# A change to a kernel

A Trainium2 kernel in Tile. Each change is traced through the code before it is run; then its result is given, and at the end why.

## The inputs

From the reference program:

~~~python
D_MODEL = 1024
BATCH = 1
SEQ = 256
DEPTH = 2
HEAD_DIM = 64
N_HEADS_A = D_MODEL // (2 * HEAD_DIM)
N_HEADS_B = D_MODEL // (2 * HEAD_DIM)
N_KV_B = N_HEADS_B // 4
N_HEADS_C = D_MODEL // HEAD_DIM
WINDOW_B = 128
DILATION_PAIRS = ((128, 1), (512, 4), (2048, 16))
BLOCK = 128
D_FF = 4 * D_MODEL
EPS = 1e-6
EVEN_IN_WIDTH = 3 * N_HEADS_A * HEAD_DIM + N_HEADS_B * HEAD_DIM + 2 * N_KV_B * HEAD_DIM
EVEN_MIX_WIDTH = (N_HEADS_A + N_HEADS_B) * HEAD_DIM
ODD_IN_WIDTH = 3 * N_HEADS_C * HEAD_DIM + N_HEADS_C
ODD_MIX_WIDTH = N_HEADS_C * HEAD_DIM
N_MIXERS = 2
N_ML_LAYERS = (DEPTH + 1) // 2
N_NSA_LAYERS = DEPTH // 2
RMS_EPS = 1e-6
LN_EPS = 1e-6
NEG_INF = -1e30
ML_INNER = 2 * D_MODEL
ML_HEADS = 4
ML_DH = ML_INNER // ML_HEADS
ML_CONV = 4
ML_QKV_BLK = 4
ML_NBLK = ML_INNER // ML_QKV_BLK
ML_CHUNK = 64
NSA_HEADS = 16
NSA_GROUPS = 4
NSA_HPG = NSA_HEADS // NSA_GROUPS
NSA_DK = 64
NSA_DV = 64
NSA_INNER = NSA_HEADS * NSA_DV
ROPE_DIM = NSA_DK // 4
CMP_BLOCK = 32
def setup_inputs(seed=0):
    out = dict(first_inputs(seed))
    for name, value in second_inputs(seed + 1).items():
        if name != "x":
            out[name + "_2"] = value
    return out
def setup_inputs(seed=0):
    import zlib
    import numpy as np
    out = dict(_drawn_inputs(seed))
    spreads = {}
    factors = {'g_mix': 3.781,
     'a_q_gain': 8.0,
     'a_k_gain': 8.0,
     'b_q_gain': 8.0,
     'b_k_gain': 8.0,
     'c_q_gain': 8.0,
     'c_k_gain': 8.0,
     'ml_norm_2': 3.593,
     'ml_conv_b_2': 3.734,
     'ml_ln_w_2': 8.0,
     'ml_skip_2': 8.0,
     'nsa_norm_2': 8.0,
     'nsa_b_gate_2': 29.739,
     'nsa_cmp_pe_2': 8.0,
     'final_norm_2': 25.84,
     'b_sinks': 38.913}
    for name, (base, spread) in spreads.items():
        noise = np.random.default_rng([zlib.crc32(name.encode()), seed]).standard_normal(out[name].shape)
        drawn = base * np.exp(spread * noise) if base else spread * noise
        out[name] = __import__('jax').numpy.asarray(drawn.astype(out[name].dtype))
    for name, factor in factors.items():
        out[name] = (out[name] * factor).astype(out[name].dtype)
    return out
~~~

## The kernel

This version passes the check below. Parts that the changes do not touch are left out, as marked.

~~~python
from contextlib import ExitStack
import numpy as np
import concourse.bass as bass
import concourse.tile as tile
from concourse import mybir
F32 = mybir.dt.float32
F32R = mybir.dt.float32r
I32 = mybir.dt.int32
AF = mybir.ActivationFunctionType
ALU = mybir.AluOpType
AX = mybir.AxisListType
PE = mybir.EngineType.PE
P = 128
T = 256
KT = 8
EPS = 1e-6
# ... lines 17 to 23 stand in the diff
PSUM = dict(s=2, t=2, o=1)
class Cols:
    def __init__(self, **widths):
        self.at, n = {}, 0
        for k, w in widths.items():
            self.at[k] = (n, w)
            n += w
        self.n = n
    def __call__(self, t, k):
        o, w = self.at[k]
        return t[:, o:o + w]
    def fill(self, arrays):
        out = np.zeros((P, self.n), np.float32)
        for k, a in arrays.items():
            o, w = self.at[k]
            a = np.asarray(a, np.float32).reshape(a.shape[0], -1)
            assert a.shape[1] == w, (k, a.shape, w)
            out[:a.shape[0], o:o + w] = a
        return out
VEC = Cols(g=48, hg=6, sink=8, bf=1, cw=64, cb=16, lnw=16, skip=16, bif=8, bg=48, pe=32)
CST = Cols(ident=128, causal=256, mlmask=256, gmask=32, gsum=8, cc=32, ss=32, cmp=30, any=2, rmask=8,
           sel=16)
MLW = Cols(wq=64, wk=64, wv=64, wqr=256, wif=1536)
class Builder:
    def __init__(self, tc, aps):
        self.tc, self.nc, self.d = tc, tc.nc, aps
# ... lines 50 to 55 stand in the diff
        with self.tc.tile_pool(name="warm", bufs=1) as pool:
            z = pool.tile([P, 512], F32, name="zero", tag="zero")
            nc.vector.memset(z, 0.0)
            ps = self.pa.tile([P, 512], F32, name="t", tag="t", bufs=PSUM["t"])
            for i in range(WARM):
                nc.tensor.matmul(ps, z[:, :P], z, start=i == 0, stop=i == WARM - 1)
        for c in range(2):
            w, hi, lo = self.chunk_tiles()
# ... lines 64 to 71 left out
            self.ready.append((hi, lo))
# ... lines 73 to 77 left out
    def cut(self, w, hi, lo, s):
        self.nc.scalar.activation(hi[:, s], w[:, s], AF.Copy)
        self.nc.vector.tensor_tensor(lo[:, s], w[:, s], hi[:, s].bitcast(F32), op=ALU.subtract)
    def prepare(self):
# ... lines 82 to 86 left out
        if self.chunk_no in RAW:
            self.ready.append(w)
        else:
            for s in (slice(0, 1024), slice(1024, 2048)):
                self.cut(w, hi, lo, s)
            self.ready.append((hi, lo))
        self.chunk_no += 1
    def chunk(self):
        while len(self.ready) <= AHEAD and self.chunk_no < self.chunks:
            self.prepare()
        return self.ready.pop(0)
    def split(self, hi, lo, src):
        self.nc.scalar.activation(hi, src, AF.Copy)
        self.nc.vector.tensor_tensor(lo, src, hi.bitcast(F32), op=ALU.subtract)
    def gemm_tok(self, n=512, spare=False):
        nc = self.nc
        if spare:
            ps = [self.pa.tile([P, 512], F32, name="s", tag="s", bufs=PSUM["s"]) for _ in range(2)]
        else:
            ps = [self.pg.tile([P, 512], F32, name="g", tag="g") for _ in range(2)]
        per = 2048 // n
        for c in range(KT // per):
            hi, lo = self.chunk()
            for k in range(per):
                kt = c * per + k
                sl = slice(k * n, k * n + n)
                for b in range(2):
                    xh = self.xh[:, kt, b * P:(b + 1) * P]
                    xl = self.xl[:, kt, b * P:(b + 1) * P]
                    nc.tensor.matmul(ps[b][:, :n], xh, hi[:, sl], start=kt == 0, stop=False)
                    nc.tensor.matmul(ps[b][:, :n], xh, lo[:, sl], start=False, stop=False)
                    nc.tensor.matmul(ps[b][:, :n], xl, hi[:, sl], start=False, stop=kt == KT - 1)
        return [p[:, :n] for p in ps]
    def gemm_small(self, hi, lo, n):
        nc = self.nc
        o = self.pg.tile([P, 512], F32, name="g", tag="g")[:n, :T]
        for kt in range(KT):
            nc.tensor.matmul(o, hi[:, kt], self.xh[:, kt], start=kt == 0, stop=False)
            nc.tensor.matmul(o, hi[:, kt], self.xl[:, kt], start=False, stop=False)
            nc.tensor.matmul(o, lo[:, kt], self.xh[:, kt], start=False, stop=kt == KT - 1)
        return o
    def bank(self):
        return {"ps": self.pg.tile([P, 2, T], F32, name="g", tag="g"), "new": True}
    def bank_add(self, bank, w, blk, acts, last):
        nc = self.nc
        hi, lo = w
        for i, (ah, al) in enumerate(acts):
            for j in range(2):
                s = slice((blk + 2 * i + j) * P, (blk + 2 * i + j + 1) * P)
                o = bank["ps"][:, j]
                nc.tensor.matmul(o, hi[:, s], ah, start=bank["new"], stop=False)
# ... lines 138 to 151 stand in the diff
        t = self.small.tile([P, n], F32, name="rs_t", tag=f"rs_t{n}", bufs=2)
        nc.vector.tensor_scalar(t.bitcast(I32), v.bitcast(I32), 1, None, op0=ALU.logical_shift_right)
        nc.vector.tensor_scalar(y.bitcast(I32), t.bitcast(I32), -1.0, float(0x5F3759DF),
                                op0=ALU.mult, op1=ALU.add)
        for c in (3.0, 12.0, 768.0):
            if n > 2:
                nc.vector.tensor_tensor(t, y, y, op=ALU.mult)
                nc.vector.tensor_tensor(t, t, v, op=ALU.mult)
# ... lines 160 to 163 left out
            nc.vector.scalar_tensor_tensor(y, t, c, y, op0=ALU.subtract, op1=ALU.mult)
        nc.vector.tensor_scalar(y, y, -1.0 / 8192.0, None, op0=ALU.mult)
    def norm_tile(self, kt, gi):
        nc = self.nc
        x = self.xT[:, kt]
        g = VEC(self.vec, "g")[:, gi * KT + kt:gi * KT + kt + 1]
        nc.scalar.activation(self.xh[:, kt], x, AF.Copy, scale=g)
        nc.vector.scalar_tensor_tensor(self.xl[:, kt], x, g, self.xh[:, kt].bitcast(F32),
                                       op0=ALU.mult, op1=ALU.subtract)
    def norm_square(self, kt):
# ... lines 174 to 178 left out
        else:
            sq = self.small.tile([P, T], F32, name="sq", tag="sq", bufs=2)
            nc.scalar.activation(sq, x, AF.Square)
            nc.vector.tensor_tensor(self.acc, self.acc, sq, op=ALU.add)
    def norm_end(self, kind, tag="t"):
        nc = self.nc
        ps = self.pa.tile([P, 512], F32, name=tag, tag=tag, bufs=PSUM[tag])
# ... lines 186 to 189 left out
        nc.vector.tensor_scalar(v, ps[:, :2], 1.0 / 1024.0, EPS, op0=ALU.mult, op1=ALU.add)
# ... lines 191 to 195 left out
    def rstd_row(self, scale=1.0):
        nc = self.nc
        ps = self.pa.tile([P, 512], F32, name="t", tag="t", bufs=PSUM["t"])
        for b in range(2):
            nc.tensor.matmul(ps[:, b * P:(b + 1) * P], self.rstd[:, b:b + 1].to_broadcast([P, P]),
                             self.ident, start=True, stop=True)
        row = self.small.tile([P, T], F32, name="row", tag="row", bufs=2)
        nc.scalar.activation(row, ps[:, :T], AF.Copy, scale=scale)
        return row
    def residual(self, n0, ps, gi, row=None, last=True):
        nc = self.nc
        x = self.xT[:, n0:n0 + 2]
        if row is not None:
            t = self.small.tile([P, 2, T], F32, name="res", tag="res", bufs=1)
            nc.vector.tensor_tensor(t, ps, row.unsqueeze(1).to_broadcast([P, 2, T]), op=ALU.mult)
            ps = t
        nc.vector.tensor_tensor(x, ps, x, op=ALU.add)
        if not last:
            return
        for kt in (n0, n0 + 1):
            if gi is not None:
# ... lines 217 to 231 stand in the diff
            hh = pool.tile([P, 32, T], F32R, name="hh", tag="hh", bufs=1)
            hl = pool.tile([P, 32, T], F32R, name="hl", tag="hl", bufs=1)
            for n in range(16):
                ps = self.gemm_feat()
                r = pool.tile([P, 2, T], F32, name="relu", tag="relu")
                s = pool.tile([P, 2, T], F32, name="rsq", tag="rsq")
                nc.scalar.activation(r, ps, AF.Relu)
                nc.vector.tensor_tensor(s, r, r, op=ALU.mult)
                self.split(hh[:, 2 * n:2 * n + 2], hl[:, 2 * n:2 * n + 2], s)
# ... lines 241 to 244 left out
            for n in range(4):
                b = self.bank()
                for c in range(4):
                    acts = [(hh[:, 8 * c + k], hl[:, 8 * c + k]) for k in range(8)]
                    self.bank_add(b, self.chunk(), 0, acts, c == 3)
                self.residual(2 * n, b["ps"], gi_next, row)
    def tok_evac(self, pool, ps, tag, sq=None, width=512, bufs=1):
        nc = self.nc
        t = pool.tile([P, 2, width], F32, name=tag, tag=tag, bufs=bufs)
        for b in range(2):
            nc.scalar.activation(t[:, b], ps[b], AF.Copy, scale=self.rstd[:, b:b + 1])
            if sq is not None:
                ss, nh = sq
                s = pool.tile([P, width], F32, name="hsq", tag="hsq", bufs=2)
                nc.scalar.activation(s[:, :nh * 64], ps[b][:, :nh * 64], AF.Square, scale=self.rstd[:, b:b + 1])
                nc.vector.tensor_reduce(ss[:, b], s[:, :nh * 64].rearrange("p (h d) -> p h d", d=64),
                                        axis=AX.X, op=ALU.add)
        return t
    def head_norm(self, pool, ss, tiles):
# ... lines 264 to 267 left out
        nc.vector.tensor_scalar(v, ss.rearrange("p b h -> p (b h)"), 1.0 / 64.0, EPS, op0=ALU.mult, op1=ALU.add)
        self.rsqrt(r.rearrange("p b h -> p (b h)"), v)
        h0 = 0
        for t, nh in tiles:
            for b in range(2):
                x = t[:, b, :nh * 64].rearrange("p (h d) -> p h d", d=64)
                nc.vector.tensor_tensor(x, x, r[:, b, h0:h0 + nh].unsqueeze(2).to_broadcast([P, nh, 64]),
                                        op=ALU.mult)
            h0 += nh
    def transposed(self, t, c0, n):
        nc = self.nc
        ps = self.pa.tile([P, 2, T], F32, name="t", tag="t", bufs=PSUM["t"])
        for i in range(n):
            for b in range(2):
                nc.tensor.transpose(ps[:, i, b * P:(b + 1) * P], t[:, b, c0 + i * P:c0 + (i + 1) * P], self.ident)
        return ps[:, :n]
    def to_feat(self, dst, t, c0, scale=None):
        ps = self.transposed(t, c0, dst.shape[1])
        self.nc.scalar.activation(dst, ps, AF.Copy, scale=1.0 if scale is None else scale)
    def stack_queries(self, dst, t, c0):
        nc = self.nc
        ps = self.transposed(t, c0, dst.shape[1])
        for e in range(2):
            own, other = slice(64 * e, 64 * e + 64), slice(64 - 64 * e, 128 - 64 * e)
            nc.scalar.activation(dst[own, :, e], ps[own], AF.Copy)
            nc.vector.tensor_tensor(dst[other, :, e], ps[own], dst[own, :, e].bitcast(F32), op=ALU.subtract)
    def stack_keys(self, dst, t, c0, scale):
        nc = self.nc
        ps = self.transposed(t, c0, dst.shape[1])
        for e in range(2):
            own = slice(64 * e, 64 * e + 64)
            sc = scale if isinstance(scale, float) else scale[own]
            for o in (e, 1 - e):
                nc.scalar.activation(dst[64 * o:64 * o + 64, :, e, o], ps[own], AF.Copy, scale=sc)
            for o in range(2):
                nc.vector.scalar_tensor_tensor(dst[64 - 64 * o:128 - 64 * o, :, e, o], ps[own], sc,
                                               dst[own, :, e, e].bitcast(F32), op0=ALU.mult, op1=ALU.subtract)
    def softmax(self, pool, srcs, table, gate=None, nsink=None, sink=None):
        nc = self.nc
        n = len(srcs)
        Ls = [pool.tile([P, 384], F32, name="L", tag="L", bufs=4) for _ in srcs]
# ... lines 309 to 312 left out
        for i, b, c, tb in blocks:
            nc.vector.tensor_tensor_reduce(Ls[i][:, c], srcs[i][b], table[:, tb], op0=ALU.add, op1=ALU.min, scale=-1.0,
                                           scalar=BIG if nsink is None else nsink, accum_out=nm[:, b, i:i + 1])
        for i, b, c, tb in blocks:
            nc.scalar.activation(Ls[i][:, c], Ls[i][:, c], AF.Exp, bias=nm[:, b, i:i + 1], scale=-1.0,
                                 accum_out=den[:, b, i:i + 1])
        if sink is not None:
            es = pool.tile([P, 2, 1], F32, name="es", tag="es", bufs=4)
            nc.scalar.activation(es, nm, AF.Exp, bias=sink, scale=1.0)
            nc.vector.tensor_tensor(den, den, es, op=ALU.add)
        inv = pool.tile([P, 2, n], F32, name="inv", tag="inv", bufs=4)
        nc.vector.reciprocal(inv, den)
        if gate is not None:
            nc.vector.tensor_tensor(inv, inv, gate, op=ALU.mult)
        for i, b, c, tb in blocks:
            if gate is not None and b:
                nc.scalar.activation(Ls[i][:, c], Ls[i][:, c], AF.Copy, scale=inv[:, b, i:i + 1])
# ... lines 330 to 332 left out
    def weights_T(self, pool, L):
        nc = self.nc
        ps = self.pa.tile([P, 512], F32, name="t", tag="t", bufs=PSUM["t"])
        for i in range(3):
            nc.tensor.transpose(ps[:, i * P:(i + 1) * P], L[:, i * P:(i + 1) * P], self.ident)
# ... lines 338 to 340 left out
    def scores(self, q, ks, extra=None):
        nc = self.nc
        s = self.pa.tile([P, 512], F32, name="s", tag="s", bufs=PSUM["s"])
        for c, t0, w in ((0, 0, P), (P, P, 2 * P)):
            for i, k in enumerate(ks):
                nc.tensor.matmul(s[:, c:c + w], q[:, t0:t0 + P], k[:, :w], start=c == 0 and i == 0,
                                 stop=extra is None and c > 0 and i == len(ks) - 1)
        if extra is not None:
# ... lines 349 to 354 left out
    def causal_heads(self, pool, qk, v, vcol, tables, yh, yl, npair, extra=None, sinks=None):
        def weights(h):
# ... lines 357 to 360 left out
            if sinks is not None:
# ... lines 362 to 364 left out
        for p in range(npair):
            o = self.pa.tile([P, 512], F32, name="o", tag="o", bufs=PSUM["o"])
            for e in range(2):
                h = 2 * p + e
                if h + LEAD < 2 * npair:
                    ahead.append(weights(h + LEAD))
                pt = self.weights_T(pool, ahead.pop(0))
                self.pv(o, 64 * e, pt, v, vcol(p, e), True, True)
            self.split(yh[:, p], yl[:, p], o[:, :T])
    def layer0(self):
        nc, tc = self.nc, self.tc
        hg = VEC(self.vec, "hg")
        with tc.tile_pool(name="l0", bufs=2) as pool:
# ... lines 378 to 383 left out
            sink = VEC(self.vec, "sink")
# ... lines 385 to 387 left out
            yh = pool.tile([P, 8, T], F32R, name="yh", tag="yh", bufs=1)
            yl = pool.tile([P, 8, T], F32R, name="yl", tag="yl", bufs=1)
# ... lines 390 to 419 left out
            self.out_proj([(yh[:, i], yl[:, i]) for i in range(4, 8)], True, 1)
    def layer1(self):
        nc, tc = self.nc, self.tc
        hg = VEC(self.vec, "hg")
        with tc.tile_pool(name="l1", bufs=2) as pool:
            wf = pool.tile([P, KT, 16], F32, name="wf", tag="wf", bufs=1)
            nc.gpsimd.dma_start(out=wf, in_=self.d["wf"])
            wfh = pool.tile([P, KT, 16], F32R, name="wfh", tag="wfh", bufs=1)
            wfl = pool.tile([P, KT, 16], F32R, name="wfl", tag="wfl", bufs=1)
            self.split(wfh, wfl, wf)
            gk = pool.tile([P, 1], F32, name="gk1", tag="gk1", bufs=1)
            nc.vector.scalar_tensor_tensor(gk, hg[:, 4:5], 0.125, hg[:, 5:6], op0=ALU.mult, op1=ALU.mult)
            yh = pool.tile([P, 8, T], F32R, name="yh", tag="yh", bufs=1)
            yl = pool.tile([P, 8, T], F32R, name="yl", tag="yl", bufs=1)
            negc = pool.tile([48, 384], F32R, name="negc", tag="negc", bufs=1)
            nc.vector.memset(negc.bitcast(F32), 0.0)
            causal = CST(self.cst, "causal")
            def forget():
# ... lines 438 to 440 left out
                a = pool.tile([16, T], F32, name="fa", tag="fa", bufs=1)
                nc.vector.tensor_tensor(f, o, row[:16], op=ALU.mult)
                nc.vector.tensor_scalar(f, f, VEC(self.vec, "bf")[:16], None, op0=ALU.add)
                self.log_sigmoid(f, a)
                one = pool.tile([16, T], F32, name="fone", tag="fone", bufs=1)
                nc.vector.memset(one, 1.0)
                c = pool.tile([16, T], F32, name="fc", tag="fc", bufs=1)
                nc.vector.tensor_tensor_scan(c, one, f, 0.0, op0=ALU.mult, op1=ALU.add)
                for a, w in ((0, P), (P, T)):
                    nc.scalar.activation(negc[:16, a:a + w], c[:, :w], AF.Copy, scale=-1.0)
                    nc.vector.scalar_tensor_tensor(negc[32:48, a:a + w], c[:, :w], -1.0, negc[:16, a:a + w].bitcast(F32),
                                                   op0=ALU.mult, op1=ALU.subtract)
            def extra(h0):
                return lambda h: (self.selr[:, h0 + h:h0 + h + 1].to_broadcast([48, P]), negc)
            for g in range(2):
# ... lines 456 to 466 left out
                for p in (0, 2):
                    qst.append(pool.tile([P, 2, 2, T], F32R, name="qst", tag=f"qst{p}", bufs=1))
                    self.stack_queries(qst[-1], q, p * P)
                    kst.append(pool.tile([P, 2, 2, 2, T], F32R, name="kst", tag=f"kst{p}", bufs=1))
                    self.stack_keys(kst[-1], k, p * P, gk)
                self.causal_heads(pool, lambda p, e: (qst[p // 2][:, p % 2, e],
                                                      [kst[p // 2][:, p % 2, e, o] for o in range(2)]), v,
                                  lambda p, e: (2 * p + e) * 64, lambda h: causal,
                                  yh[:, 4 * g:], yl[:, 4 * g:], 4, extra=extra(8 * g))
            self.out_proj([(yh[:, i], yl[:, i]) for i in range(4)], False)
            self.out_proj([(yh[:, i], yl[:, i]) for i in range(4, 8)], True, 3)
    def log_sigmoid(self, f, a):
        nc = self.nc
        nc.vector.scalar_tensor_tensor(a, f, -1.0, f, op0=ALU.mult, op1=ALU.min)
        nc.scalar.activation(a, a, AF.Exp)
        nc.scalar.activation(a, a, AF.Ln, bias=1.0)
        nc.vector.scalar_tensor_tensor(f, f, 0.0, a, op0=ALU.min, op1=ALU.subtract)
    def mlstm_fold(self):
        nc, tc = self.nc, self.tc
        with tc.tile_pool(name="mlw", bufs=1) as tmp:
# ... lines 487 to 491 left out
            for s, nm in enumerate(("wq", "wk", "wv")):
                w = MLW(mlw, nm).rearrange("p (x i) -> p (x i)", i=4)
                tv = t.rearrange("p (xi c) -> p xi c", c=8)
                nc.vector.tensor_tensor(tv, w.unsqueeze(2).to_broadcast([P, 64, 8]),
                                        wif[:, s].rearrange("p x i c -> p (x i) c"), op=ALU.mult)
                dst = (self.W8[:, 0], w3, self.W8[:, 1])[s]
                nc.vector.tensor_reduce(dst, t.rearrange("p (x i c) -> p x c i", i=4, c=8),
                                        axis=AX.X, op=ALU.add)
            nc.vector.tensor_tensor(self.W8[:, 0], self.W8[:, 0], w3, op=ALU.add)
            tv = t[:, :256].rearrange("p (xi j) -> p xi j", j=4)
            nc.vector.tensor_tensor(tv, MLW(mlw, "wk").unsqueeze(2).to_broadcast([P, 64, 4]),
                                    MLW(mlw, "wqr").rearrange("p (xi j) -> p xi j", j=4), op=ALU.mult)
            nc.vector.tensor_reduce(self.G, t[:, :256].rearrange("p (x i j) -> p x j i", i=4, j=4),
                                    axis=AX.X, op=ALU.add)
    def mlstm(self):
        nc, tc = self.nc, self.tc
        vec, cst = self.vec, self.cst
        G, W8 = self.G, self.W8
        with tc.tile_pool(name="ml", bufs=2) as pool:
            cw = pool.tile([P, 64], F32, name="cw", tag="cw", bufs=1)
            cb = pool.tile([P, 16], F32, name="cb", tag="cb", bufs=1)
            nc.vector.tensor_scalar(cw, VEC(vec, "cw"), 0.5, None, op0=ALU.mult)
            nc.vector.tensor_scalar(cb, VEC(vec, "cb"), 0.5, None, op0=ALU.mult)
# ... lines 515 to 519 left out
            gps = self.pa.tile([P, T], F32, name="o", tag="o", bufs=PSUM["o"])
            gsb = pool.tile([P, T], F32, name="gsb", tag="gsb", bufs=1)
            nc.vector.memset(gsb, 0.0)
            def z_tiles(n, ps=None):
                ps = self.gemm_feat() if ps is None else ps
                z = zs[:, 2 * n:2 * n + 2]
                nc.vector.tensor_tensor(z, ps, row2.unsqueeze(1).to_broadcast([P, 2, T]), op=ALU.mult)
                u = pool.tile([P, 2, T], F32, name="zu", tag="zu", bufs=1)
                nc.scalar.activation(u, z, AF.Tanh)
                nc.vector.scalar_tensor_tensor(z.rearrange("p j t -> p (j t)"), u.rearrange("p j t -> p (j t)"), 1.0,
                                               z.rearrange("p j t -> p (j t)"), op0=ALU.add, op1=ALU.mult)
            def x_tiles(n, ps):
                xi = pool.tile([P, 2, T + 3], F32, name="xi", tag="xi", bufs=2)
                nc.vector.memset(xi[:, :, :3], 0.0)
                nc.vector.tensor_tensor(xi[:, :, 3:], ps, row.unsqueeze(1).to_broadcast([P, 2, T]), op=ALU.mult)
# ... lines 535 to 539 left out
                for j in range(2):
                    f = 2 * n + j
                    nc.scalar.activation(c[:, j], xi[:, j, 3:], AF.Identity, scale=cwv[:, f, 3:4], bias=cb[:, f:f + 1])
                for k in range(3):
                    for j in range(2):
                        nc.vector.scalar_tensor_tensor(c[:, j], xi[:, j, k:k + T], cwv[:, 2 * n + j, k:k + 1], c[:, j],
                                                       op0=ALU.mult, op1=ALU.add)
                nc.scalar.activation(uf, cf, AF.Tanh)
                nc.vector.scalar_tensor_tensor(xc[:, 2 * n:2 * n + 2].rearrange("p j t -> p (j t)"), uf, 1.0, cf,
                                               op0=ALU.add, op1=ALU.mult)
                def products():
                    vps = self.pa.tile([P, 2, T], F32, name="s", tag="s", bufs=PSUM["s"])
# ... lines 552 to 555 left out
                    for i in range(4):
                        f = 2 * n + i // 2
                        src = xi[:, i // 2, 3:] if i % 2 else xc[:, f]
                        nc.tensor.matmul(gps[32 * i:32 * i + 8], W8[:, i % 2, f], src, start=n == 0, stop=n == 7)
                    nc.scalar.activation(v[:, :, 2 * n * P:(2 * n + 2) * P], vps, AF.Copy)
# ... lines 561 to 567 left out
            order = [n for m in range(4) for n in (2 * m, 2 * m + 1, None)]
            with tc.manual_schedule(engines={PE}):
                between = {i: {} for i in range(14)}
                between[1][2] = [lambda: self.norm_end("rsqrt")]
                between[2][1] = [factor]
                ps = []
                for i, n in enumerate(order):
                    ps.append((n, self.gemm_feat(between[i])))
                    if i < 2:
                        continue
                    for n, p in ps:
# ... lines 579 to 629 stand in the diff
                        f = 4 * h + 2 * n + j
                        bd = pool.tile([P, P], F32, name="bd", tag="bd", bufs=2)
                        nc.vector.tensor_tensor(bd.rearrange("p (m i) -> p m i", i=4),
                                                CST(cst, "gmask").unsqueeze(2).to_broadcast([P, 32, 4]),
# ... lines 634 to 639 stand in the diff
                w = pool.tile([P, 384], F32, name="mw", tag="mw", bufs=2)
                nc.vector.scalar_tensor_tensor(w[:, :T], mp[:, :T], ec[:, 0, h:h + 1], mlm,
                                               op0=ALU.subtract, op1=ALU.max)
# ... lines 643 to 648 stand in the diff
                for k in range(4):
# ... lines 650 to 655 stand in the diff
                ag = pool.tile([P, 2, 2], F32, name="lag", tag="lag", bufs=2)
                for b in range(2):
                    tag = "so"[b]
                    np_ = self.pa.tile([P, 512], F32, name=tag, tag=tag, bufs=PSUM[tag])
                    for s in range(b + 1):
                        pw = w[:, b * P:(b + 1) * P] if s == 0 else w[:, T:]
                        nc.tensor.matmul(np_, pw, v[:, s, h * 512:(h + 1) * 512], start=s == 0, stop=s == b)
                    for s in range(b + 1):
# ... lines 664 to 667 left out
                    nps.append(np_)
# ... lines 669 to 671 left out
                nc.vector.tensor_tensor(st[:, 0], st[:, 0], floor[:, :, h], op=ALU.max)
                nc.vector.reciprocal(st[:, 1], st[:, 0])
                nc.vector.tensor_tensor(st[:, 2], st[:, 1], st[:, 1], op=ALU.mult)
                nc.vector.tensor_tensor(st[:, 3], st[:, 2], ag[:, :, 1], op=ALU.mult)
                nc.vector.tensor_scalar(st[:, 3], st[:, 3], EPS, None, op0=ALU.add)
                self.rsqrt(st[:, 4], st[:, 3])
                nc.vector.tensor_tensor(st[:, 4], st[:, 4], st[:, 1], op=ALU.mult)
                nc.vector.scalar_tensor_tensor(st[:, 5], ag[:, :, 0], -1.0, st[:, 4], op0=ALU.mult, op1=ALU.mult)
                hn = []
                for b in range(2):
# ... lines 682 to 687 stand in the diff
                        f = 4 * h + 2 * n + j
                        for b in range(2):
                            nc.tensor.transpose(tp[:, j, b * P:(b + 1) * P],
                                                hn[b][:, (2 * n + j) * P:(2 * n + j + 1) * P], self.ident)
# ... lines 692 to 710 stand in the diff
        with tc.tile_pool(name="nsa", bufs=2) as pool, ExitStack() as stack:
            tmp = stack.enter_context(tc.tile_pool(name="cmp", bufs=1))
            wgr = tmp.tile([P, KT * 48 + 256], F32, name="wgr", tag="wgr", bufs=1)
            nc.gpsimd.dma_start(out=wgr, in_=self.d["wg"])
            w2 = wgr[:, KT * 48:].rearrange("p (s c) -> p s c", s=2)
            wgh = tmp.tile([P, KT, 48], F32R, name="wgh", tag="wgh", bufs=1)
            wgl = tmp.tile([P, KT, 48], F32R, name="wgl", tag="wgl", bufs=1)
            self.split(wgh, wgl, wgr[:, :KT * 48].rearrange("p (k c) -> p k c", k=KT))
            cc = CST(cst, "cc").rearrange("p (b c) -> p b c", b=2)
            sn = CST(cst, "ss").rearrange("p (b c) -> p b c", b=2)
            def rope(dst, src, nh, b):
# ... lines 722 to 725 left out
                nc.vector.tensor_tensor(a[:, :nh], s3[:, :, :16], cc[:, b].unsqueeze(1).to_broadcast([P, nh, 16]),
                                        op=ALU.mult)
                nc.vector.tensor_tensor(t[:, :nh, :8], s3[:, :, 8:16],
                                        sn[:, b, :8].unsqueeze(1).to_broadcast([P, nh, 8]), op=ALU.mult)
                nc.vector.tensor_tensor(t[:, :nh, 8:], s3[:, :, :8],
                                        sn[:, b, 8:].unsqueeze(1).to_broadcast([P, nh, 8]), op=ALU.mult)
                nc.vector.tensor_tensor(d3[:, :, :16], a[:, :nh], t[:, :nh], op=ALU.add)
            kst = pool.tile([P, 2, 2, 2, 2, T], F32R, name="kst", tag="kst", bufs=1)
            kv = []
            for s in range(2):
# ... lines 736 to 742 left out
                kv.append(t)
            E = tmp.tile([P, 2, 5, P], F32, name="E", tag="E", bufs=1)
            nc.vector.memset(E[:, :, 4], 0.0)
            nc.vector.tensor_copy(E[:, :, 4, :16], VEC(vec, "pe").rearrange("p (s k) -> p s k", s=2))
# ... lines 747 to 751 left out
            for s in range(2):
                ps = self.gemm_feat()
# ... lines 754 to 763 left out
            def compress():
                for s in range(2):
                    w1 = self.chunk()
                    hp = self.pa.tile([P, 512], F32, name="s", tag="s", bufs=PSUM["s"])
# ... lines 768 to 773 left out
                    nc.vector.tensor_scalar(hc, hp[:, :60], 0.5, pb, op0=ALU.mult, op1=ALU.add)
                    hu = tmp.tile([P, 60], F32, name="hu", tag="hu", bufs=2)
                    nc.scalar.activation(hu, hc, AF.Tanh)
                    nc.vector.scalar_tensor_tensor(hc, hu, 1.0, hc, op0=ALU.add, op1=ALU.mult)
                    op = self.pa.tile([P, 512], F32, name="t", tag="t", bufs=PSUM["t"])
                    if s == 0:
                        nc.tensor.matmul(op[:, :60], w2[:, 0], hc, start=True, stop=True)
                        opv = op[:, :60].rearrange("p (i e c) -> p i e c", e=2, c=15)
                        for e in range(2):
                            nc.scalar.activation(kcT[64 * e:64 * e + 64, :, e], opv[64 * e:64 * e + 64, :, e],
                                                 AF.Copy, scale=0.125)
                        continue
                    for g in range(2):
# ... lines 787 to 793 left out
                        for i in range(4):
                            for e in range(2):
                                m = CST(cst, "rmask")[:, 2 * i + e:2 * i + e + 1]
                                nc.scalar.activation(vcb[:, g, i, 64 * e:64 * e + 64], op[:, 64 * g:64 * g + 64],
                                                     AF.Copy, scale=m)
            gsb = pool.tile([48, T], F32, name="ngs", tag="ngs", bufs=1)
            nc.scalar.activation(gsb, self.gemm_small(wgh, wgl, 48), AF.Copy)
            gt = self.pa.tile([P, 2, 48], F32, name="t", tag="t", bufs=PSUM["t"])
            for b in range(2):
                nc.tensor.transpose(gt[:, b], gsb[:, b * P:(b + 1) * P], self.ident[:48, :48])
            gate = pool.tile([P, 2, 3, 16], F32, name="gate", tag="gate", bufs=1)
            for b in range(2):
                gb = gate[:, b].rearrange("p r h -> p (r h)")
                nc.vector.scalar_tensor_tensor(gb, gt[:, b], self.rstd[:, b:b + 1], VEC(vec, "bg"),
                                               op0=ALU.mult, op1=ALU.add)
            gf = gate.rearrange("p b r h -> p (b r h)")
            nc.scalar.activation(gf, gf, AF.Exp, scale=-1.0)
            nc.vector.tensor_scalar(gf, gf, 1.0, None, op0=ALU.add)
            nc.vector.reciprocal(gf, gf)
            anyc = CST(cst, "any")
            for b in range(2):
                nc.vector.tensor_scalar(gate[:, b, 0], gate[:, b, 0], anyc[:, b:b + 1], None, op0=ALU.mult)
            yh = pool.tile([P, 8, T], F32R, name="yh", tag="yh", bufs=1)
            yl = pool.tile([P, 8, T], F32R, name="yl", tag="yl", bufs=1)
            causal = CST(cst, "causal")
            cmpm = CST(cst, "cmp").rearrange("p (b c) -> p b c", b=2)
            def zproj(n):
                ps = self.gemm_feat()
                z = pool.tile([P, 2, T], F32, name="nz", tag="nz", bufs=1)
                nc.vector.tensor_tensor(z, ps, row2.unsqueeze(1).to_broadcast([P, 2, T]), op=ALU.mult)
                u = pool.tile([P, 2, T], F32, name="zu", tag="zu", bufs=1)
                nc.scalar.activation(u, z, AF.Tanh)
                nc.vector.scalar_tensor_tensor(z.rearrange("p j t -> p (j t)"), u.rearrange("p j t -> p (j t)"), 1.0,
                                               z.rearrange("p j t -> p (j t)"), op0=ALU.add, op1=ALU.mult)
                return z
            def queries(g):
# ... lines 830 to 832 left out
                for b in range(2):
                    nc.scalar.activation(q[:, b], ps[b], AF.Copy, scale=self.rstd[:, b:b + 1])
                    nc.scalar.activation(qr[:, b], ps[b], AF.Copy, scale=self.rstd[:, b:b + 1])
# ... lines 836 to 838 left out
                for p in (0, 2):
                    qs = pool.tile([P, 2, 2, T], F32R, name="qst", tag=f"qst{p}", bufs=1)
                    self.stack_queries(qs, qr, p * P)
                    qst.append(qs)
                    self.to_feat(qT[:, p:p + 2], q, p * P)
                return qT, qst
            def compressed(g, qT):
                cs = self.pa.tile([P, 2, 4, 30], F32, name="s", tag="s", bufs=PSUM["s"])
# ... lines 847 to 852 left out
                for b in range(2):
                    nc.vector.tensor_tensor(x[:, b, :, :15], cs[:, b].rearrange("p i (e c) -> p (i e) c", c=15),
                                            cmpm[:, b].unsqueeze(1).to_broadcast([P, 8, 15]), op=ALU.add)
                m = pool.tile([P, 16], F32, name="cm", tag="cm", bufs=1)
                nc.vector.tensor_reduce(m, xv, axis=AX.X, op=ALU.max)
                nc.vector.tensor_tensor(xv, xv, m.unsqueeze(2).to_broadcast([P, 16, 15]), op=ALU.subtract)
                nc.scalar.activation(xv, xv, AF.Exp)
                den = pool.tile([P, 16], F32, name="cd", tag="cd", bufs=1)
                nc.vector.tensor_reduce(den, xv, axis=AX.X, op=ALU.add)
# ... lines 862 to 864 left out
                nc.vector.tensor_tensor(xv, xv, den.unsqueeze(2).to_broadcast([P, 16, 15]), op=ALU.mult)
                tp = self.pa.tile([P, 512], F32, name="t", tag="t", bufs=PSUM["t"])
                for b in range(2):
                    nc.tensor.transpose(tp[:, b * P:(b + 1) * P], x[:, b].rearrange("p h c -> p (h c)"), self.ident)
# ... lines 869 to 901 left out
            def gated(p, z):
                nc.vector.tensor_tensor(z, osb[:, p], z, op=ALU.mult)
                self.split(yh[:, p], yl[:, p], z)
# ... lines 905 to 919 left out
    def finish(self, pool, yh, yl):
# ... lines 921 to 932 left out
        for n in range(2):
            hi, lo = self.chunk()
            for b in range(2):
                tok, x = slice(b * P, b * P + P), out[b][:, n]
                last = n == 1 and b == 1
# ... lines 938 to 967 left out
    def build(self, upto=99):
        nc, tc = self.nc, self.tc
        with tc.tile_pool(name="keep", bufs=1) as keep, \
# ... lines 971 to 973 left out
                tc.tile_pool(name="pa", bufs=1, space=bass.MemoryType.PSUM) as self.pa:
            self.vec = keep.tile([P, VEC.n], F32, name="vec", tag="vec")
            self.cst = keep.tile([P, CST.n], F32, name="cst", tag="cst")
            self.xT = keep.tile([P, KT, T], F32, name="xT", tag="xT")
            self.xh = keep.tile([P, KT, T], F32R, name="xh", tag="xh")
            self.xl = keep.tile([P, KT, T], F32R, name="xl", tag="xl")
# ... lines 980 to 988 left out
            steps = [self.layer0, lambda: self.mlp(2), self.layer1, lambda: self.mlp(4), self.mlstm, self.nsa]
# ... lines 990 to 997 left out
    return np.take(a, order, axis=axis).reshape(s)
# ... lines 999 to 1015 left out
def layout(i):
# ... lines 1017 to 1047 left out
    vec = VEC.fill(dict(
# ... lines 1049 to 1055 left out
        bif=allp(f["ml_b_if_2"][0]),
# ... lines 1057 to 1077 left out
    gsum = np.zeros((P, 8))
# ... lines 1079 to 1081 left out
    cst = CST.fill(dict(
        ident=np.eye(P), causal=np.where(ok, 0.0, -BIG), mlmask=np.concatenate([diagT, np.zeros((P, P))], 1),
# ... lines 1084 to 1115 left out
~~~

## The check

Each version is built for the chip and then run in the instruction-level simulator with its race detector on. The run must end, and the outputs must be finite and agree with the reference within bounds. A version can fail by a data race, a semaphore race, a deadlock, NaN or inf, wrong values, a read of memory that it has not written, or a refusal by the build. The simulator fills memory that was never written with NaN and refuses most reads of bytes that still belong to an earlier tile. Tile gives a tile its slot at its first write; tiles of one tag take their slots in the order in which the code first writes them, while other ready work may be reordered; a deadlock over slots is found when the kernel is built. The race detector takes semaphore waits and drains, with what follows from them, as order. Queue order serves between TensorE's matmuls and transposes, except in the row-tile case below; on another engine it does not order a compute instruction's write after an earlier compute instruction's read, whatever the distance. It also counts as data races, when nothing orders them, two engines on one PSUM bank and 32-partition quadrant, reads included; two matmuls from different row tiles of one tiling mode into one bank and quadrant; and two Pool instructions in which different Q7 cores both read or both write the same 16 partitions, the cores being counted from each operand's start partition. A wait on an engine's compute instruction covers its earlier compute instructions. Most reads of SBUF or PSUM bytes last written under another tensor's name are refused, padding included.

## Change 1, to the kernel above

~~~diff
--- before.py
+++ after.py
@@ -17,7 +17,9 @@
 BIG = 1e30
 AHEAD = 2
 LEAD = 1
-LAG = (2, 2)
+LAG = (2, 4)
+FILL = ((1, 2, 1, 6), (1, 2, 1, 6), (0, 0, 1, 14), (0, 0, 0, 12))
+START = ((4, 0), (4, 6))
 WARM = 3
 TAPS = 0
 RAW = (125, 126)
@@ -50,6 +52,7 @@
         self.chunk_no = 0
         self.chunks = aps["w"].shape[0]
         self.ready = []
+        self.work = []
     def begin(self):
         nc = self.nc
         nc.sync.dma_start(out=self.vec, in_=self.d["vec"])
@@ -138,14 +141,20 @@
                 bank["new"] = False
                 nc.tensor.matmul(o, hi[:, s], al, start=False, stop=False)
                 nc.tensor.matmul(o, lo[:, s], ah, start=False, stop=last and j == 1 and i == len(acts) - 1)
-    def gemm_feat(self, between={}):
+    def feat_steps(self, done):
         b = self.bank()
         w = self.chunk()
         for k in range(KT):
+            self.bank_add(b, w, 2 * k, [(self.xh[:, k], self.xl[:, k])], k == KT - 1)
+            if k == KT - 1:
+                done(b["ps"])
+            yield
+    def gemm_feat(self, between={}):
+        ps = []
+        for k, _ in enumerate(self.feat_steps(ps.append), 1):
             for f in between.get(k, ()):
                 f()
-            self.bank_add(b, w, 2 * k, [(self.xh[:, k], self.xl[:, k])], k == KT - 1)
-        return b["ps"]
+        return ps[0]
     def rsqrt(self, y, v):
         nc = self.nc
         n = v.shape[-1]
@@ -217,15 +226,28 @@
                 self.norm_tile(kt, gi)
         for kt in (n0, n0 + 1):
             self.norm_square(kt)
-    def out_proj(self, acts, last, gi=None):
+    def out_steps(self, acts, last, gi=None):
+        n = len(acts)
         for q in range(2):
             banks = [self.bank() for _ in range(2)]
-            for k in range(0, len(acts), 4):
-                w = self.chunk()
-                for i in range(2):
-                    self.bank_add(banks[i], w, 8 * i, acts[k:k + 4], k + 4 == len(acts))
-            for i in range(2):
-                self.residual(4 * q + 2 * i, banks[i]["ps"], gi, None, last)
+            for k in range(n):
+                if k % 4 == 0:
+                    w = self.chunk()
+                    order = [(k + j, i, j) for i in range(2) for j in range(4)]
+                for kk, i, j in order[2 * (k % 4):2 * (k % 4) + 2]:
+                    self.bank_add(banks[i], w, 8 * i + 2 * j, [acts[kk]], kk == n - 1)
+                    if kk == n - 1:
+                        self.residual(4 * q + 2 * i, banks[i]["ps"], gi, None, last)
+                    yield
+    def out_proj(self, acts, last, gi=None):
+        for _ in self.out_steps(acts, last, gi):
+            pass
+    def fill(self, n=1 << 30):
+        while n and self.work:
+            if next(self.work[0], self) is self:
+                self.work.pop(0)
+            else:
+                n -= 1
     def mlp(self, gi_next):
         nc, tc = self.nc, self.tc
         with tc.tile_pool(name="mlp", bufs=2) as pool:
@@ -579,51 +601,10 @@
                         if n is None:
                             z_tiles(i // 3, p)
                         else:
-                            at = max(order.index(n) + LAG[0], 3), LAG[1]
+                            at = max((order.index(n) + LAG[0], LAG[1]), START[n] if n < 2 else (0, 0))
                             between[at[0]].setdefault(at[1], []).append(x_tiles(n, p))
                     ps = []
-                for i in (12, 13):
-                    for k in sorted(between[i]):
-                        for f in between[i][k]:
-                            f()
-            gt = pool.tile([P, 2, 8], F32, name="gt", tag="gt", bufs=1)
-            for i in range(4):
-                nc.scalar.activation(gsb[32 * i:32 * i + 8], gps[32 * i:32 * i + 8], AF.Copy)
-            gq = self.pa.tile([P, 2, 8], F32, name="t", tag="t", bufs=PSUM["t"])
-            for b in range(2):
-                nc.tensor.matmul(gq[:, b], gsb[:, b * P:(b + 1) * P], CST(cst, "gsum"), start=True, stop=True)
-            nc.vector.tensor_tensor(gt, gq, VEC(vec, "bif").unsqueeze(1).to_broadcast([P, 2, 8]), op=ALU.add)
-            ft = pool.tile([P, 2, 4], F32, name="ft", tag="ft", bufs=1)
-            fa = pool.tile([P, 2, 4], F32, name="mfa", tag="mfa", bufs=1)
-            nc.vector.tensor_copy(ft, gt[:, :, 4:])
-            self.log_sigmoid(ft, fa)
-            gp = self.pa.tile([P, 512], F32, name="t", tag="t", bufs=PSUM["t"])
-            for b in range(2):
-                nc.tensor.transpose(gp[:4, b * P:(b + 1) * P], gt[:, b, :4], self.ident)
-                nc.tensor.transpose(gp[:4, T + b * P:T + (b + 1) * P], ft[:, b], self.ident)
-            gr = pool.tile([4, 2, T], F32, name="gr", tag="gr", bufs=1)
-            nc.scalar.activation(gr.rearrange("p a t -> p (a t)"), gp[:4], AF.Copy)
-            one = pool.tile([4, T], F32, name="mone", tag="mone", bufs=1)
-            nc.vector.memset(one, 1.0)
-            bc = pool.tile([4, T], F32, name="mb", tag="mb", bufs=1)
-            nc.vector.tensor_tensor_scan(bc, one, gr[:, 1], 0.0, op0=ALU.mult, op1=ALU.add)
-            er = pool.tile([4, T], F32, name="me", tag="me", bufs=1)
-            nc.vector.tensor_tensor(er, gr[:, 0], bc, op=ALU.subtract)
-            mr = pool.tile([4, T], F32, name="mm", tag="mm", bufs=1)
-            nc.vector.tensor_tensor_scan(mr, one, er, 0.0, op0=ALU.mult, op1=ALU.max)
-            mrow = pool.tile([4, T], F32, name="mrow", tag="mrow", bufs=1)
-            nc.vector.tensor_tensor(mrow, bc, mr, op=ALU.add)
-            cp = self.pa.tile([P, 2, 2, 4], F32, name="t", tag="t", bufs=PSUM["t"])
-            for b in range(2):
-                nc.tensor.transpose(cp[:, 0, b], er[:, b * P:(b + 1) * P], self.ident[:4, :4])
-                nc.tensor.transpose(cp[:, 1, b], mrow[:, b * P:(b + 1) * P], self.ident[:4, :4])
-            ec = pool.tile([P, 2, 4], F32, name="ec", tag="ec", bufs=1)
-            nc.vector.tensor_copy(ec, cp[:, 0])
-            floor = pool.tile([P, 2, 4], F32, name="floor", tag="floor", bufs=1)
-            nc.scalar.activation(floor, cp[:, 1], AF.Exp, scale=-1.0)
-            mlm = CST(cst, "mlmask")
-            ys = []
-            for h in range(4):
+            def keys(h):
                 for n in range(2):
                     kps = self.pa.tile([P, 2, T], F32, name="s", tag="s", bufs=PSUM["s"])
                     for j in range(2):
@@ -634,6 +615,7 @@
                                                 G[:, f].unsqueeze(1).to_broadcast([P, 32, 4]), op=ALU.mult)
                         nc.tensor.matmul(kps[:, j], bd, xc[:, f], start=True, stop=True)
                     nc.scalar.activation(yk[:, 2 * n:2 * n + 2], kps, AF.Copy)
+            def decay(h):
                 mp = self.pa.tile([P, 512], F32, name="s", tag="s", bufs=PSUM["s"])
                 nc.tensor.matmul(mp[:, :T], self.ident[:4, h:h + 1].to_broadcast([4, P]), mr,
                                  start=True, stop=True)
@@ -643,6 +625,8 @@
                 nc.vector.scalar_tensor_tensor(w[:, T:], mp[:, P:T], ec[:, 1, h:h + 1], mlm[:, :P],
                                                op0=ALU.subtract, op1=ALU.max)
                 nc.scalar.activation(w, w, AF.Exp, scale=-1.0)
+                return w
+            def weigh(h, w):
                 sp = self.pa.tile([P, 512], F32, name="s", tag="s", bufs=PSUM["s"])
                 for k in range(4):
                     nc.tensor.matmul(sp[:, :T], yk[:, k, :P], xc[:, 4 * h + k], start=k == 0, stop=k == 3)
@@ -650,6 +634,7 @@
                     nc.tensor.matmul(sp[:, T:384], yk[:, k, P:], xc[:, 4 * h + k, P:],
                                      start=k == 0, stop=k == 3)
                 nc.vector.tensor_tensor(w, sp[:, :384], w, op=ALU.mult)
+            def values(h, w):
                 nps = []
                 dp = self.pa.tile([P, 512], F32, name="t", tag="t", bufs=PSUM["t"])
                 bn = pool.tile([P, 2, 6], F32, name="lbn", tag="lbn", bufs=2)
@@ -682,6 +667,8 @@
                     x = pool.tile([P, 512], F32, name="hn", tag="hn", bufs=2)
                     nc.scalar.activation(x, nps[b], AF.Identity, scale=st[:, 4, b:b + 1], bias=st[:, 5, b:b + 1])
                     hn.append(x)
+                return hn
+            def heads_out(h, hn):
                 for n in range(2):
                     tp = self.pa.tile([P, 2, T], F32, name="t", tag="t", bufs=PSUM["t"])
                     for j in range(2):
@@ -692,19 +679,87 @@
                         nc.scalar.activation(xc[:, f], xc[:, f], AF.Copy, scale=VEC(vec, "skip")[:, f:f + 1])
                         nc.vector.scalar_tensor_tensor(xc[:, f], tp[:, j], VEC(vec, "lnw")[:, f:f + 1], xc[:, f],
                                                        op0=ALU.mult, op1=ALU.add)
-            for n in range(4, 8):
-                z_tiles(n)
-            for g in range(2):
-                yh, yl = self.xh, self.xl
-                if g:
-                    yh = pool.tile([P, 8, T], F32R, name="yh", tag="yh", bufs=1)
-                    yl = pool.tile([P, 8, T], F32R, name="yl", tag="yl", bufs=1)
-                for n in range(4):
-                    f = 8 * g + 2 * n
+            def gated(h, yh, yl):
+                for n in range(2):
+                    f = 4 * h + 2 * n
+                    o = f % 8
                     z = zs[:, f:f + 2]
                     nc.vector.tensor_tensor(z, z, xc[:, f:f + 2], op=ALU.mult)
-                    self.split(yh[:, 2 * n:2 * n + 2], yl[:, 2 * n:2 * n + 2], z)
-                self.out_proj([(yh[:, i], yl[:, i]) for i in range(8)], g == 1, 5)
+                    self.split(yh[:, o:o + 2], yl[:, o:o + 2], z)
+            mlm = CST(cst, "mlmask")
+            with tc.manual_schedule(engines={PE}):
+                self.work = [self.feat_steps(lambda ps, n=n: z_tiles(n, ps)) for n in range(4, 8)]
+                keys(0)
+                for i in (12, 13):
+                    for k in sorted(between[i]):
+                        self.fill(3)
+                        for f in between[i][k]:
+                            f()
+                gt = pool.tile([P, 2, 8], F32, name="gt", tag="gt", bufs=1)
+                for i in range(4):
+                    nc.scalar.activation(gsb[32 * i:32 * i + 8], gps[32 * i:32 * i + 8], AF.Copy)
+                self.fill(1)
+                gq = self.pa.tile([P, 2, 8], F32, name="t", tag="t", bufs=PSUM["t"])
+                for b in range(2):
+                    nc.tensor.matmul(gq[:, b], gsb[:, b * P:(b + 1) * P], CST(cst, "gsum"), start=True, stop=True)
+                nc.vector.tensor_tensor(gt, gq, VEC(vec, "bif").unsqueeze(1).to_broadcast([P, 2, 8]), op=ALU.add)
+                ft = pool.tile([P, 2, 4], F32, name="ft", tag="ft", bufs=1)
+                fa = pool.tile([P, 2, 4], F32, name="mfa", tag="mfa", bufs=1)
+                nc.vector.tensor_copy(ft, gt[:, :, 4:])
+                self.log_sigmoid(ft, fa)
+                self.fill(3)
+                gp = self.pa.tile([P, 512], F32, name="t", tag="t", bufs=PSUM["t"])
+                for b in range(2):
+                    nc.tensor.transpose(gp[:4, b * P:(b + 1) * P], gt[:, b, :4], self.ident)
+                    nc.tensor.transpose(gp[:4, T + b * P:T + (b + 1) * P], ft[:, b], self.ident)
+                gr = pool.tile([4, 2, T], F32, name="gr", tag="gr", bufs=1)
+                nc.scalar.activation(gr.rearrange("p a t -> p (a t)"), gp[:4], AF.Copy)
+                one = pool.tile([4, T], F32, name="mone", tag="mone", bufs=1)
+                nc.vector.memset(one, 1.0)
+                bc = pool.tile([4, T], F32, name="mb", tag="mb", bufs=1)
+                nc.vector.tensor_tensor_scan(bc, one, gr[:, 1], 0.0, op0=ALU.mult, op1=ALU.add)
+                er = pool.tile([4, T], F32, name="me", tag="me", bufs=1)
+                nc.vector.tensor_tensor(er, gr[:, 0], bc, op=ALU.subtract)
+                mr = pool.tile([4, T], F32, name="mm", tag="mm", bufs=1)
+                nc.vector.tensor_tensor_scan(mr, one, er, 0.0, op0=ALU.mult, op1=ALU.max)
+                mrow = pool.tile([4, T], F32, name="mrow", tag="mrow", bufs=1)
+                nc.vector.tensor_tensor(mrow, bc, mr, op=ALU.add)
+                self.fill(3)
+                cp = self.pa.tile([P, 2, 2, 4], F32, name="t", tag="t", bufs=PSUM["t"])
+                for b in range(2):
+                    nc.tensor.transpose(cp[:, 0, b], er[:, b * P:(b + 1) * P], self.ident[:4, :4])
+                    nc.tensor.transpose(cp[:, 1, b], mrow[:, b * P:(b + 1) * P], self.ident[:4, :4])
+                ec = pool.tile([P, 2, 4], F32, name="ec", tag="ec", bufs=1)
+                nc.vector.tensor_copy(ec, cp[:, 0])
+                floor = pool.tile([P, 2, 4], F32, name="floor", tag="floor", bufs=1)
+                nc.scalar.activation(floor, cp[:, 1], AF.Exp, scale=-1.0)
+                w = decay(0)
+                self.fill(1)
+                weigh(0, w)
+                yh = pool.tile([P, 8, T], F32R, name="yh", tag="yh", bufs=1)
+                yl = pool.tile([P, 8, T], F32R, name="yl", tag="yl", bufs=1)
+                for h in range(4):
+                    f = FILL[h]
+                    if h < 3:
+                        keys(h + 1)
+                    self.fill(f[0])
+                    hn = values(h, w)
+                    self.fill(f[1])
+                    if h < 3:
+                        w = decay(h + 1)
+                        self.fill(f[2])
+                        weigh(h + 1, w)
+                    self.fill(f[3])
+                    heads_out(h, hn)
+                    if h == 1:
+                        self.fill()
+                        gated(0, self.xh, self.xl)
+                        gated(1, self.xh, self.xl)
+                        self.work = [self.out_steps([(self.xh[:, i], self.xl[:, i]) for i in range(8)], False),
+                                     self.out_steps([(yh[:, i], yl[:, i]) for i in range(8)], True, 5)]
+                    if h > 1:
+                        gated(h, yh, yl)
+                self.fill()
     def nsa(self):
         nc, tc = self.nc, self.tc
         vec, cst = self.vec, self.cst
~~~

### Trace

1. The diff, hunk by hunk:
   - Constants: `LAG` becomes (2, 4); `FILL` and `START` are new.
   - `self.work = []` is new.
   - `gemm_feat` is rebuilt on a generator `feat_steps`, which takes a tag "g" bank and one chunk and yields after each k.
   - `out_proj` is rebuilt on `out_steps` (two "g" banks, four chunks per call with eight acts). `fill` advances `self.work`.
   - The slot for `products` becomes `max((order.index(n) + LAG[0], LAG[1]), START[n] if n < 2 else (0, 0))`.
   - The gate chain and the head loop are cut into `keys`, `decay`, `weigh`, `values`, `heads_out` and `gated`, under `manual_schedule(engines={PE})`, with `fill` calls between them. Tags "s", "t", "o" and "g" and the tiles yk, xc, zs, yh, yl, xh and xl are touched.

2. `fill`. `next(self.work[0], self) is self` is true only when the generator is exhausted; a yield gives None, so n drops by one. With `n=1 << 30` it drains the list. An empty list ends the loop at `while n and self.work`. Nothing is lost here.

3. `feat_steps`. For k = 0..7 it calls `bank_add(b, w, 2 * k, ...)`; at k = 7 it calls `done(b["ps"])` before the yield. In `gemm_feat`, `done` is `ps.append`, so `ps[0]` exists after the loop. In the work list, `lambda ps, n=n: z_tiles(n, ps)` binds n. Bank start comes from `bank["new"]`, stop from `last`. These matmuls match the old ones.

4. The hook positions. The old code ran `between.get(k, ())` for k in 0..7, before bank_add k. The new code is `for k, _ in enumerate(self.feat_steps(ps.append), 1)`, so k takes 1, 2, ..., 8, each after k bank_adds. Keys 1 to 7 keep their place, and key 8 becomes legal. Key 0 is never looked up. Question: does any entry use key 0?

5. `order` is [0, 1, None, 2, 3, None, 4, 5, None, 6, 7, None]. The loop skips to the next trip while `i < 2`, so at i = 2 `ps` holds n = 0, 1 and None.
   - n = 0: index 0 gives (2, 4); `START[0]` is (4, 0); the tuple maximum is (4, 0).
   - n = 1: index 1 gives (3, 4); `START[1]` is (4, 6); the maximum is (4, 6).
   - n = 2: index 3 gives (5, 4). n = 5: index 7 gives (9, 4).
   - n = 6: index 9 gives (11, 4). n = 7: index 10 gives (12, 4), left for the later loop.

   So `between[4]` is {0: [products of 0], 6: [products of 1]}, filled at i = 2.

6. At i = 4, `gemm_feat(between[4])` asks for keys 1..8. Key 6 runs the closure for n = 1; key 0 is not asked for. Could another place run it? The only other consumer printed is `for i in (12, 13): for k in sorted(between[i])`, which visits 12 and 13 only. The closure for n = 0 is therefore never called, on any schedule, since this is Python tracing.

7. What n = 0's closure would have done. `products` holds `nc.tensor.matmul(gps[32 * i:32 * i + 8], W8[:, i % 2, f], src, start=n == 0, stop=n == 7)` and `nc.scalar.activation(v[:, :, 2 * n * P:(2 * n + 2) * P], vps, AF.Copy)`. Two things go missing: the only `start=True` for gps, and the write of v columns 0 to 255.

8. Effect on gps. The first matmul into it is now n = 1's, with start False. The PSUM page of the Trainium skill says that such a matmul adds where has_written is set and overwrites where it is clear, and that bits persist. gps takes tag "o", bufs 1, whose earlier holders in `causal_heads` were written by matmuls (`self.pv`, its body left out). Where those bits are set, the first n = 1 matmul adds onto bytes left under an earlier tile's name, a refused read. Where they are clear, on a chip the n = 1 term overwrites and the n = 0 term is simply absent.

9. Effect on v. `values(0, w)` runs `nc.tensor.matmul(np_, pw, v[:, s, h * 512:(h + 1) * 512], ...)` with h = 0, so columns 0 to 511. Columns 256 to 511 come from n = 1; columns 0 to 255 have no printed writer. The allocation of v is left out, but the visible write is per n. Those bytes are either never written or hold an earlier tile's data. Both are refused reads.

10. A build refusal or slot cycle would come earlier, so the "s", "t" and "o" order is checked.
    - "o": gps is released by the four copies into gsb, whose input matmuls precede `values(0)` on PE. No cycle there.
    - "s": in `values(h)`, b = 0 holds one "s" until the hn copy. `decay(h+1)` takes the other, and `weigh` needs one back. The readers of mp are two Vector ops needing only mp, ec and mlm, so its slot is freed without later PE work.
    - "t": dp and the transposes are read by Vector or Scalar only.

    No cycle shows.

11. "g" slots. The bank count is in left-out lines. Only one generator is advanced at a time, and `out_steps` holds two banks, as the old `out_proj` did. Its residual for i = 0 now comes before the last four bank_adds of i = 1, which frees a bank sooner.

12. `out_steps` indices, n = 8. At k = 0 `order` is (0,0,0), (1,0,1), (2,0,2), (3,0,3), (0,1,0) and so on, two per k. At k = 4 the acts are 4..7; (7,0,3) closes bank 0 and (7,1,3) closes bank 1. Blocks are `8 * i + 2 * j`, up to 14, plus 1, inside 16 blocks of 128. Chunks per q: two, as before.

13. xh and xl reuse. `gated(0, self.xh, self.xl)` overwrites what z tiles 4..7 read. `self.fill()` at h == 1 issues all remaining feat_steps first, so Tile records the write after those reads. The second generator's `norm_tile` writes xh after the first generator has ended, since `fill` works through `work[0]` in order.

14. `keys(0)` now precedes the closure for n = 7. It reads xc[0..3], written in `x_tiles` outside `products`. Closed by `nc.vector.scalar_tensor_tensor(xc[:, 2 * n:2 * n + 2]...`, which runs at the call of `x_tiles`.

15. Weighing. The dropped closure at key 0 is certain. It is met first at the n = 1 gate matmul into gps if stale bits are set there; the v read of head 0 comes later. Both are reads of bytes no writer of that tile produced. NaN, if the v bytes were fresh and let through, or wrong values from the missing gate term, are lesser possibilities. No build refusal shows. The forecast is a refused read.

Verdict before the run: it reads memory that it has not written, or goes out of bounds (chance of passing: 3 in 100).

### Result

The version read memory that it had not written, or went out of bounds.

~~~text
RuntimeError: Attempt to read data for psum tensor o_6663 (id: 183) accessed memory that's potentially conflicting with
  - o_4342 (line 388, 
~~~

## Trying a fix

Steps 6 to 8 found this fault. The refused tensor o_6663 is likely gps; the earlier o_4342, with line 388, matches the "o" tile of `causal_heads`; the message is cut there. `START[0]` needs a consumed key: (3, 8) is consumed, and precedes `x_tiles(2)` reusing n = 0's xi slot.

~~~diff
--- before.py
+++ after.py
@@ -20,5 +20,5 @@
 LAG = (2, 4)
 FILL = ((1, 2, 1, 6), (1, 2, 1, 6), (0, 0, 1, 14), (0, 0, 0, 12))
-START = ((4, 0), (4, 6))
+START = ((3, 8), (4, 6))
 WARM = 3
 TAPS = 0
~~~

At i = 2 the closure for n = 0 enters `between[3]` under key 8, which the next `gemm_feat` reaches. It restores `start=True` on gps and v columns 0 to 255, before n = 1 at (4, 6). Its TensorE place is still just before the matmuls of i = 4. No tile or bank is added. The remaining risk is a race in the rearranged head loop that the first fault hid; the printed orders show none. Chance of passing: 85 in 100.

The patched version passed the check.

The run confirms that a consumed key for n = 0 ends the refused read; the patched version was not run on a chip. The patch cures the fault: `products` of n = 0 now runs after the last `bank_add` of i = 3. It gives up only the literal slot (4, 0). `gemm_feat` still ignores key 0, and serving it there is the other place to mend.

## Why change 1 failed

The deciding rule is the PSUM page's: without `first_mm` a matmul adds where the bit is set. The refusal of old bytes is the checker's. That one of the n = 1 gate matmuls is the reader is likely, since the message names no instruction.

In the kernel before the change, `between.get(k, ())` ran from k = 0 and the slot key was `LAG[1]`, 2.

A chip would be harmed: the n = 0 gate terms and the copy into v columns 0 to 255 are missing whatever the bits hold (not run).

The trace in hindsight. Step 6 decided it, with step 5's arithmetic, whose slots agree when recounted.

Step 8 left the bits open; the message settles that a read of an earlier "o" tile is met, so that branch came first. Step 9's second fault, v columns 0 to 255, stays unreported; the patched version lacks it, because the n = 0 closure runs there. Steps 8, 9, 10 and 11 rested partly on left-out lines: the body of `pv`, the allocation of v, the use of dp and the "g" bank count. The passing run removes the doubt over slots.

To carry over. When a loop that looks hooks up by key is rewritten with a new counter, list every key that the scheduling table can produce and check that each is visited. If a dropped hook holds the only start matmul of an accumulation, on a chip the next matmul adds to an earlier tile's PSUM bytes where the bits are set, and where they are clear the dropped term is simply missing.
